# A change to a kernel

A Trainium2 kernel in raw Bass. Each change is traced through the code before it is run; then its result is given, and at the end why.

## The inputs

From the reference program:

~~~python
D_MODEL = 2048
BATCH = 1
SEQ = 256
DEPTH = 1
DEC_BATCH = 8
DEC_SEQ = 1
PAST_LEN = 1024
PAGE_SIZE = 128
A_HEADS = 8
A_DH = 128
A_W = A_HEADS * A_DH
MOBA_BLOCK = 256
MOBA_TOPK = 3
MOBA_Q_CHUNK = 32
T5_BUCKETS = 32
T5_MAX_DIST = 128
R_HEADS = 4
R_DK = 256
R_DV = 256
R_KW = R_HEADS * R_DK
R_VW = R_HEADS * R_DV
RET_CHUNK = 128
RET_ROPE_BASE = 10000.0
M_HEADS = 4
M_DH = 256
M_W = M_HEADS * M_DH
N_MEM = 256
D_FF = 5632
EPS = 1e-6
NEG_INF = -1e30
IN_SECTIONS = (A_W, A_W, A_W, R_KW, R_KW, R_VW, R_VW, M_W)
SPLIT_POINTS = tuple(int(s) for s in np.cumsum(IN_SECTIONS)[:-1])
IN_COLS = int(sum(IN_SECTIONS))
kernel_name = "hybrid_moba_retention_memory_decoder_step"
_drawn_inputs = setup_inputs
def setup_inputs(seed: int = 0) -> dict:
    key = jax.random.key(seed)
    ks = iter(jax.random.split(key, 48))
    n_pages = PAST_LEN // PAGE_SIZE
    used = DEC_BATCH * n_pages
    n_pool = used + used // 4
    def nrm(shape, scale):
        return jax.random.normal(next(ks), shape, jnp.float32) * scale
    def gain(shape):
        return 1.0 + nrm(shape, 0.05)
    page_table = jax.random.permutation(next(ks), n_pool)[:used].reshape(DEC_BATCH, n_pages).astype(jnp.int32)
    return {
        "x_prompt": nrm((BATCH, SEQ, D_MODEL), 1.0),
        "x_sample": nrm((DEC_BATCH, DEC_SEQ, D_MODEL), 1.0),
        "mem_prompt": nrm((BATCH, N_MEM, D_MODEL), 1.0),
        "cache_k": nrm((DEPTH, n_pool, PAGE_SIZE, A_HEADS, A_DH), 1.0),
        "cache_v": nrm((DEPTH, n_pool, PAGE_SIZE, A_HEADS, A_DH), 1.0),
        "cache_mem_k": nrm((DEPTH, DEC_BATCH, N_MEM, M_HEADS, M_DH), 1.0),
        "cache_mem_v": nrm((DEPTH, DEC_BATCH, N_MEM, M_HEADS, M_DH), 1.0),
        "state_ret": nrm((DEPTH, DEC_BATCH, R_HEADS, R_DK, R_DV), 0.1),
        "page_table": page_table,
        "t5_table": nrm((T5_BUCKETS, A_HEADS), 0.5),
        "ffn1_norm": gain((DEPTH, D_MODEL)),
        "ffn1_w1": nrm((DEPTH, D_MODEL, D_FF), D_MODEL ** -0.5),
        "ffn1_w3": nrm((DEPTH, D_MODEL, D_FF), D_MODEL ** -0.5),
        "ffn1_w2": nrm((DEPTH, D_FF, D_MODEL), D_FF ** -0.5),
        "mix_norm": gain((DEPTH, D_MODEL)),
        "mem_norm": gain((DEPTH, D_MODEL)),
        "w_in": nrm((DEPTH, D_MODEL, IN_COLS), D_MODEL ** -0.5),
        "w_mem_kv": nrm((DEPTH, D_MODEL, 2 * M_W), D_MODEL ** -0.5),
        "w_gate": nrm((DEPTH, D_MODEL, 3 * D_MODEL), D_MODEL ** -0.5),
        "b_gate": nrm((DEPTH, 3 * D_MODEL), 0.1),
        "w_br_moba": nrm((DEPTH, A_W, D_MODEL), A_W ** -0.5),
        "w_br_ret": nrm((DEPTH, R_VW, D_MODEL), R_VW ** -0.5),
        "w_br_mem": nrm((DEPTH, M_W, D_MODEL), M_W ** -0.5),
        "w_out": nrm((DEPTH, D_MODEL, D_MODEL), D_MODEL ** -0.5),
        "ffn2_norm": gain((DEPTH, D_MODEL)),
        "ffn2_w1": nrm((DEPTH, D_MODEL, D_FF), D_MODEL ** -0.5),
        "ffn2_w3": nrm((DEPTH, D_MODEL, D_FF), D_MODEL ** -0.5),
        "ffn2_w2": nrm((DEPTH, D_FF, D_MODEL), D_FF ** -0.5),
        "final_norm": gain((D_MODEL,)),
    }
def setup_inputs(seed=0):
    import zlib
    import numpy as np
    out = dict(_drawn_inputs(seed))
    spreads = {}
    factors = {'b_gate': 4.43, 'ffn2_norm': 3.003}
    for name, (base, spread) in spreads.items():
        noise = np.random.default_rng([zlib.crc32(name.encode()), seed]).standard_normal(out[name].shape)
        drawn = base * np.exp(spread * noise) if base else spread * noise
        out[name] = jnp.asarray(drawn.astype(out[name].dtype))
    for name, factor in factors.items():
        out[name] = (out[name] * factor).astype(out[name].dtype)
    return out
~~~

## The kernel

This version passes the check below. Parts that the changes do not touch are left out, as marked.

~~~python
import numpy as np
import concourse.bass as bass
import concourse.mybir as mybir
F32 = mybir.dt.float32
F32R = mybir.dt.float32r
I32 = mybir.dt.int32
ALU = mybir.AluOpType
ACT = mybir.ActivationFunctionType
AX = mybir.AxisListType
P = 128
D_MODEL, SEQ, DEC, PAST, PAGE = 2048, 256, 8, 1024, 128
A_HEADS, A_DH, MOBA_BLOCK, MOBA_TOPK, T5_BUCKETS, T5_MAX_DIST = 8, 128, 256, 3, 32, 128
R_HEADS, R_DK, R_DV, ROPE_BASE = 4, 256, 256, 10000.0
M_HEADS, M_DH, N_MEM = 4, 256, 256
BR_W = 1024
D_FF, EPS, NEG_INF = 5632, 1e-6, -1e30
N = SEQ + DEC
KT = D_MODEL // P
BT = BR_W // P
UK, UC = 8, 256
NPAGES = PAST // PAGE
N_BLOCKS = PAST // MOBA_BLOCK
HID = 16
FFN_BLOCKS = [(0, 16), (16, 16), (32, 12)]
B_MEM = 0
# ... lines 26 to 32 stand in the diff
B_END = B_FFN2 + FFN_BODIES
C_QA, C_QR, C_QM = 0, 3 * BR_W, 7 * BR_W
# ... lines 35 to 64 left out
def build(nc, d, o, sem, PS, block):
    base = -(-nc.sbuf_base // 64) * 64
    def at(name, shape, offset, dt=F32):
        return nc.alloc_sbuf_tensor_at(name, [P, *shape], dt, offset=base + offset)
    ROWT = N * 4
    A_X = 0
    A_H = A_X + KT * ROWT
    A_HID = A_H + 2 * KT * ROWT
    A_RAW = A_HID + 2 * HID * ROWT
    A_SPLIT = A_RAW + 4 * UK * UC * 4
    A_EV = A_SPLIT + 4 * UK * UC * 4
    A_SMALL = A_EV + 8 * ROWT
    A_MID = A_SMALL + 1856
    xT = at("xT", [KT, N], A_X)
    hH = at("hH", [KT, N], A_H, F32R)
    hL = at("hL", [KT, N], A_H + KT * ROWT, F32R)
# ... lines 81 to 85 left out
    EV = at("EV", [8, N], A_EV)
    off = A_SMALL
    def small(name, shape, dt=F32):
# ... lines 89 to 96 left out
    ptab = small("ptab", [DEC * NPAGES], I32)
# ... lines 98 to 102 left out
    MX = small("MX", [2, 2, 2])
    G_FFN1, G_MIX, G_MEM, G_FFN2, G_FINAL, G_BIAS = 0, 16, 32, 48, 64, 80
# ... lines 105 to 113 left out
    T8 = BT * ROWT
    HB = A_HID + 2 * BT * ROWT
    orH = at("orH", [BT, N], A_HID, F32R)
    orL = at("orL", [BT, N], A_HID + T8, F32R)
# ... lines 118 to 131 left out
    orS2 = at("orS2", [BT, DEC], HB + 2 * ROWT + 64 + 4096 + 8192 + 256)
    state = [at("state0", [R_HEADS, 2, R_DV], A_MID + 3 * T8),
# ... lines 134 to 158 stand in the diff
    qmS = at("qmS", [BR_W], A_MID + T8 + 16384)
    kvM = at("kvM", [4, BR_W], A_MID + T8)
# ... lines 161 to 167 stand in the diff
    t5row = at("t5row", [2 * SEQ], A_EV + 5184)
    def dec_tiles(kind, where, pages, heads):
# ... lines 170 to 182 left out
    DA = dec_tiles("A", DEC_A, NPAGES, A_HEADS)
# ... lines 184 to 190 stand in the diff
    silu_ready, prod_ready, hid_hi = sem("silu_ready"), sem("prod_ready"), sem("hid_hi")
    sig_ready, merge_step = sem("sig_ready"), sem("merge_step")
    rot_step = sem("rot_step")
# ... lines 194 to 201 stand in the diff
    stored = sem("stored")
    kept = sem("kept")
    turned, turn_out = sem("turned"), sem("turn_out")
    att_ps, att_sb, o_ps, o_sq, ms_ps, ms_ev, r_done, kd_ready, s_ps, s_out = map(sem, (
# ... lines 206 to 210 left out
    s_scaled, s_new, s_read, s_back, os_out = sem("s_scaled"), sem("s_new"), sem("s_read"), [
        sem(f"s_back{p}") for p in range(2)], sem("os_out")
    a_s, a_p, a_max, a_exp, a_norm, a_pt, a_ptc, a_o, a_hi, a_lo = map(sem, (
        "a_s", "a_p", "a_max", "a_exp", "a_norm", "a_pt", "a_ptc", "a_o", "a_hi", "a_lo"))
    bias_in = [sem(f"bias_in{p}") for p in range(2)]
    t5_ps, t5_ready = sem("t5_ps"), sem("t5_ready")
    kv_full = [sem(f"kv_full{s}") for s in range(4)]
    kv_used = [sem(f"kv_used{s}") for s in range(4)]
    qb_in = [sem(f"qb_in{s}") for s in range(2)]
    kq_ready = sem("kq_ready")
    gate_ps, sum_ps, d_sb, d_exp, d_max, d_maxall, d_logit = map(sem, (
# ... lines 222 to 228 stand in the diff
        turns.append((name, srcs, rows, width, dest))
# ... lines 230 to 244 left out
    def turn_samples(name, src, dest):
        for g in range(2):
            turn(name, [(src[:, 4 * g + k, SEQ:N], k) for k in range(4)], DEC, P,
                 dest[g * 512:(g + 1) * 512])
# ... lines 249 to 252 left out
    class RowDest:
        def __init__(self, t, *ix):
            self.t, self.ix = t, ix
# ... lines 256 to 267 stand in the diff
    for tt in range(2):
# ... lines 269 to 276 left out
    def turns_until(name):
        return turns_of(name)[-1][0] + 1
    def pe_turns(pe, name):
        for q, (_, srcs, rows_out, width, _) in turns_of(name):
            if q >= 2:
                pe.wait_ge(turn_out, q - 1)
            for src, block in srcs:
                n = src.shape[0]
                last = nc.tensor.transpose(PS[0:rows_out, q % 2, block * width:(block + 1) * width],
                                           src, ident[0:n, 0:n])
            last.then_inc(turned, 1)
    def act_turns(act, name):
        for q, (_, srcs, rows_out, width, dest) in turns_of(name):
            act.wait_ge(turned, q + 1)
            nc.scalar.activation(dest, PS[0:rows_out, q % 2, 0:len(srcs) * width].rearrange(
                "p (a c) -> p a c", a=len(srcs)), ACT.Copy).then_inc(turn_out, 1)
    def wait_count(eng, s, n):
        if not (isinstance(n, int) and n <= 0):
            eng.wait_ge(s, n)
    def first_apart(eng, n, body):
# ... lines 297 to 305 stand in the diff
        for c in range(2):
            for u in range(4):
                sp_unit(sp, B, c, u, W[(u % 2) * UK * P:(u % 2 + 1) * UK * P,
                                       bass.ds(col + 512 * c + UC * (u // 2), UC)])
    def sp_ffn(sp, B0, w1, w3, w2):
        B = B0
        for t0, n in FFN_BLOCKS:
# ... lines 313 to 319 left out
            nk = n // 2
            with sp.Fori(0, 2) as i:
                for c in range(2):
                    for u in range(4):
                        k0 = t0 + (u % 2) * nk
# ... lines 325 to 342 stand in the diff
            act.wait_ge(unit_used, 8 * B + 4 * c + u - 1)
        nc.scalar.activation(splitH[:, u % 2, 0:nk, :], raw[:, u, 0:nk, :], ACT.Copy).then_inc(hi_ready, 1)
    def dve_split(dve, B, c, u, nk=UK):
# ... lines 346 to 348 left out
    def split_body(split, eng, B, evac, nks=(8, 8, 8, 8), last=False):
        for c in range(2):
            split(eng, B, c, 2, nks[2])
            split(eng, B, c, 3, nks[3])
            if not (last and c == 1):
                nB, n_c = (B, 1) if c == 0 else (B + 1, 0)
                split(eng, nB, n_c, 0)
                split(eng, nB, n_c, 1)
            evac(B, c)
    def pe_unit(pe, B, c, u, rhs, tiles, n, start, stop):
        H, L = rhs
# ... lines 360 to 372 left out
    def pe_drained(pe, B):
        pe.wait_ge(set_free[0], B)
        pe.wait_ge(set_free[1], B)
    def pe_wide(pe, B, rhs, n=N, nk=UK):
        for c in range(2):
            pe_step_free(pe, B, c)
            for u in range(4):
                pe_unit(pe, B, c, u, rhs, range((u % 2) * nk, (u % 2 + 1) * nk), n, u % 2 == 0, u % 2 == 1)
    def pe_ffn(pe, B0):
        B = B0
        for _, n in FFN_BLOCKS:
# ... lines 384 to 387 left out
            pe_drained(pe, B)
# ... lines 389 to 405 stand in the diff
        def evac(B, c):
# ... lines 407 to 435 left out
        B, ups = B0, which * FFN_UPS
        on_act = split is act_split
        for blk, (_, n) in enumerate(FFN_BLOCKS):
# ... lines 439 to 454 left out
        src, n, _ = norm_args(name)
# ... lines 456 to 464 left out
        _, n, _ = norm_args(name)
# ... lines 466 to 476 left out
    def dve_norm(dve, link, name, out=None):
        src, n, g = norm_args(name)
# ... lines 479 to 632 left out
    class Kind:
        def __init__(self, name, heads, dt, et, causal, qT, kT, vtok, oH, oL, scale, q0):
            self.name, self.heads, self.dt, self.et, self.causal = name, heads, dt, et, causal
            self.qT, self.kT, self.vtok, self.oH, self.oL, self.scale = qT, kT, vtok, oH, oL, scale
# ... lines 637 to 644 stand in the diff
            if q >= 2:
                pe.wait_ge(a_p, q - 1)
# ... lines 647 to 755 left out
    class Decode:
        def __init__(self, name, pages, heads, kv, qB, t, qscr, base, scale, oT, oL):
            self.name, self.pages, self.heads, self.kv, self.qB, self.t = name, pages, heads, kv, qB, t
# ... lines 759 to 773 stand in the diff
                    n = p * K.pages + g
# ... lines 775 to 801 stand in the diff
                    ).then_inc(kv_used[s], 1)
    def dve_softmax(dve, link, K):
        t = K.t
        w = DEC * K.heads
        S, L = t["S"], t["L"]
# ... lines 807 to 811 left out
                nc.vector.tensor_copy(t["gate"][:, :, n, :], g2[:, :, n, 0, :])
            link(nc.vector.tensor_copy(t["excl"][:, :, 0, :], g2[:, :, 0, 1, :]))
            for n in range(N_BLOCKS):
                last = nc.vector.tensor_tensor(t["gate"][:, :, n, :], t["gate"][:, :, n, :], g2[:, :, n, 1, :], ALU.add)
# ... lines 816 to 823 left out
                    link(nc.vector.tensor_tensor(dst, t["gate"][:, :, m, :], t["gate"][:, :, n, :],
                                                 ALU.is_ge if m < n else ALU.is_gt))
# ... lines 826 to 865 left out
    def act_softmax(act, K):
        act.wait_ge(d_logit, K.q + 1)
        last = nc.scalar.activation(K.t["L"][:, :, :, :], K.t["L"][:, :, :, :], ACT.Exp)
        if K.name == "A":
            last = nc.scalar.activation(K.t["eo"][:, :, :], K.t["om"][:, :, :], ACT.Exp)
        last.then_inc(d_exp, 1)
    def pool_softmax(pool, K):
        pool.wait_ge(d_max, K.q + 1)
        nc.gpsimd.partition_all_reduce(K.t["mx"][:, :, :].rearrange("p b h -> p (b h)"),
                                       K.t["mp"][:, :, :].rearrange("p b h -> p (b h)"), P,
                                       bass.bass_isa.ReduceOp.max).then_inc(d_maxall, 1)
# ... lines 877 to 884 stand in the diff
                             K.t["S"][:, :, :, :].rearrange("p b g h -> p (b g h)"), start=True, stop=True
# ... lines 886 to 889 left out
    def pe_values(pe, K):
        pe.wait_ge(d_prob, K.q + 1)
        def body(i):
# ... lines 893 to 906 left out
    def dve_values(dve, K):
        s = (2 * K.pages - 1) % 4
        with dve.Fori(0, DEC // 2) as i:
            for p in range(2):
                n = K.base + DEC * K.pages + (p + 1) * K.pages - 1
# ... lines 912 to 920 stand in the diff
            link(nc.vector.tensor_tensor(t["o2"][:, :, :], vaS[:, :, :], t["eo"][:, :, :].rearrange("p b h -> p h b"),
# ... lines 922 to 928 stand in the diff
            d4 = dst[:, 4 * c:4 * c + 4, :]
            n = d4.shape[-1]
            nc.scalar.activation(d4, PS[:, 4 * c:4 * c + 4, 0:n], ACT.Copy).then_inc(set_free[c], 1)
        return evac
# ... lines 933 to 938 left out
    def rotate_evac(dve, link, dst, scale):
        def evac(B, c):
# ... lines 941 to 943 left out
            for h in range(2):
# ... lines 945 to 953 left out
                if h == 0:
# ... lines 955 to 1007 stand in the diff
            first_apart(eng, 4, body)
# ... lines 1009 to 1017 left out
    def _(sp):
# ... lines 1019 to 1023 left out
        sp.dma_start(xtok[:, :, :], d["x_prompt"].rearrange("(t p) c -> p t c", p=P)).then_inc(x_in, 16)
        sp.dma_start(stok[0:DEC, :], d["x_sample"]).then_inc(x_in, 16)
        sp_wide(sp, 0, d["w_mem_kv"], 0)
        sp_wide(sp, 1, d["w_mem_kv"], BR_W)
# ... lines 1028 to 1036 stand in the diff
        sp_ffn(sp, B_FFN2, d["ffn2_w1"], d["ffn2_w3"], d["ffn2_w2"])
        y0 = turns_of("y")[0][0]
        sp.wait_ge(turn_out, y0 + 8)
        sp.dma_start(o["y_prompt"].rearrange("(t p) c -> p t c", p=P), ytok[:, :, :]).then_inc(y_sent, 16)
# ... lines 1041 to 1044 left out
    def _(pool):
# ... lines 1046 to 1050 left out
        pool.dma_start(o["mem_v_prompt"].rearrange("(t p) c -> p t c", p=P), mvTok0[:, :, :]).then_inc(stored, 16)
        pool.dma_start(scratch["mv"].rearrange("(t p) c -> p t c", p=P), mvTok0[:, :, :]).then_inc(kept, 16)
# ... lines 1053 to 1059 stand in the diff
        pool.dma_start(decay[:, :, :], d["decay"]).then_inc(decay_in, 16)
        pool.wait_ge(turn_out, turns_until("r"))
        pool.dma_start(scratch["vr"], vrS[0:DEC, :]).then_inc(kept, 16)
# ... lines 1063 to 1069 left out
        pool.wait_ge(r_done, R_HEADS)
        pool_states(pool)
# ... lines 1072 to 1084 stand in the diff
        pool.dma_start(o["k_sample"], rows[0:DEC, 0, :]).then_inc(stored, 16)
        pool.dma_start(o["v_sample"], rows[0:DEC, 1, :]).then_inc(stored, 16)
# ... lines 1087 to 1113 stand in the diff
        pe.wait_ge(gain_in, 96)
# ... lines 1115 to 1131 left out
        pe_drained(pe, B_IN)
        pe_norm(pe, "mix")
        pe.wait_ge(norm_done, 3)
        with pe.Fori(0, 4) as i:
            pe_wide(pe, i + B_IN_R, (hH, hL))
        pe_drained(pe, B_IN_A)
        pe_turns(pe, "r")
        pe.wait_ge(turn_out, turns_until("r"))
        pe_retention(pe)
        pe.wait_ge(s_out, R_HEADS)
        pe_states(pe)
        pe.wait_ge(samp_sq, 1)
        for et in range(2):
            last = nc.tensor.matmul(PS[:, 5, 0:R_HEADS * DEC], ones[:, :],
# ... lines 1146 to 1154 stand in the diff
            nc.tensor.matmul(PS[:, 2, A_HEADS * g:A_HEADS * (g + 1)], bkd[0:T5_BUCKETS, g * P:(g + 1) * P],
                             t5w[0:T5_BUCKETS, :], start=True, stop=True)
        nc.tensor.matmul(PS[:, 2, 64:64 + A_HEADS], ones[0:1, :], t5w[0:1, :],
# ... lines 1158 to 1183 stand in the diff
        pe_norm(pe, "ffn2")
# ... lines 1185 to 1191 left out
    def _(act):
# ... lines 1193 to 1214 left out
        act.wait_ge(kept, 48)
        act_retention(act)
        act_states(act)
# ... lines 1218 to 1238 stand in the diff
        act.wait_ge(set_free[1], B_FFN2)
# ... lines 1240 to 1246 left out
    def _(dve):
        link = Link(dve, dve_link)
# ... lines 1249 to 1284 left out
        link(nc.vector.tensor_tensor(orS2[:, :, :], orS2[:, :, :], grT[:, :, SEQ:N], ALU.mult))
# ... lines 1286 to 1323 stand in the diff
        dve.wait_ge(set_free[1], B_FFN2)
# ... lines 1325 to 1361 left out
        PS = ctx.enter_context(nc.psum_tensor("PS", [P, 8, 512], F32))
# ... lines 1363 to 1366 left out
~~~

## The check

Each version is built for the chip and then run in the instruction-level simulator with its race detector on. The run must end, and the outputs must be finite and agree with the reference within bounds. A version can fail by a data race, a semaphore race, a deadlock, NaN or inf, wrong values, a read of memory that it has not written, or a refusal by the build. The simulator fills memory that was never written with NaN and refuses most reads of bytes that still belong to an earlier tile.

## Change 1, to the kernel above

~~~diff
--- before.py
+++ after.py
@@ -26,7 +26,7 @@
 B_FFN1 = B_MEM + 2
 FFN_BODIES = sum(n // 4 + 2 for _, n in FFN_BLOCKS)
 B_IN = B_FFN1 + FFN_BODIES
-B_IN_R, B_IN_A, B_IN_M = B_IN, B_IN + 4, B_IN + 7
+B_IN_R, B_IN_M, B_IN_A = B_IN, B_IN + 4, B_IN + 5
 B_GATE = B_IN + 8
 B_OUT = B_GATE + 12
 B_FFN2 = B_OUT + 2
@@ -134,25 +134,25 @@
              at("state1", [R_HEADS, 2, R_DV], A_MID + 4 * T8 + 8192)]
     sqb = at("sqb", [2, 2, SEQ], A_EV)
     attb = at("attb", [2, 2, SEQ], A_EV + 4096)
-    oaH = at("oaH", [BT, N], HB, F32R)
-    oaL = at("oaL", [BT, N], HB + T8, F32R)
+    oaH = at("oaH", [BT, N], A_MID + 34816, F32R)
+    oaL = at("oaL", [BT, N], A_MID + 34816 + T8, F32R)
     qaT = at("qaT", [BT, N], A_MID)
     kaT = at("kaT", [BT, N], A_MID + T8)
     vaT = at("vaT", [BT, N], A_MID + 2 * T8)
     vaTok = at("vaTok", [2, BR_W], A_MID + 3 * T8)
-    rows = at("rows", [3, BR_W], A_MID + 3 * T8 + 8192)
+    rows = at("rows", [3, BR_W], A_X)
     kaTok = at("kaTok", [2, BR_W], A_EV)
-    bias = at("bias", [2, 2, SEQ], A_MID + 3 * T8 + 8192 + 12288)
-    AD = A_MID + 16384
+    bias = at("bias", [2, 2, SEQ], A_X + 12288)
+    vaS = at("vaS", [BT, DEC], A_MID + 4 * T8)
+    own = at("own", [BT, DEC], A_MID + 4 * T8 + 256)
+    biasD = at("biasD", [NPAGES, A_HEADS], A_MID + 4 * T8 + 512)
     kvA = at("kvA", [4, BR_W], A_MID)
-    qBA = at("qBA", [2, BR_W], AD)
-    SMALL_D = A_MID + 3 * T8 + 8192 + 12288
-    vaS = at("vaS", [BT, DEC], SMALL_D + 4096)
-    own = at("own", [BT, DEC], SMALL_D + 4352)
-    biasD = at("biasD", [NPAGES, A_HEADS], SMALL_D + 4608)
-    DEC_A = A_MID + 3 * T8
-    omH = at("omH", [BT, N], A_MID + 2 * KT * ROWT, F32R)
-    omL = at("omL", [BT, N], A_MID + 2 * KT * ROWT + T8, F32R)
+    qBA = at("qBA", [2, BR_W], A_MID + 16384)
+    DEC_A = A_MID + 24576
+    Sb = at("Sb", [2, NPAGES, A_HEADS], A_EV + 4 * ROWT)
+    accT = at("accT", [KT, N], A_X)
+    omH = at("omH", [BT, N], HB, F32R)
+    omL = at("omL", [BT, N], HB + T8, F32R)
     qmT = at("qmT", [BT, N], A_MID)
     mkT = at("mkT", [BT, N_MEM], A_MID + T8)
     mvTok = at("mvTok", [2, BR_W], A_MID + T8 + 8192)
@@ -161,7 +161,7 @@
     qBM = at("qBM", [2, BR_W], A_MID)
     mgH = at("mgH", [KT, N], A_MID, F32R)
     mgL = at("mgL", [KT, N], A_MID + KT * ROWT, F32R)
-    assert A_MID + 3 * KT * ROWT <= nc.sbuf_usable_end - base
+    assert A_MID + 34816 + 2 * T8 <= nc.sbuf_usable_end - base
     t5w = at("t5w", [A_HEADS], A_EV)
     bkp = at("bkp", [SEQ], A_EV + 64)
     bkd = at("bkd", [PAST], A_EV + 1088)
@@ -184,7 +184,7 @@
     DM = dec_tiles("M", A_EV, 2, M_HEADS)
     scratch = {n: nc.dram_tensor(f"scratch_{n}", list(s), F32, kind="Internal").ap() for n, s in {
         "t5": (A_HEADS, P, 2 * SEQ), "qa": (DEC, BR_W), "vr": (DEC, BR_W), "qm": (DEC, BR_W),
-        "mkT": (P, BT * N_MEM), "mv": (N_MEM, BR_W)}.items()}
+        "mkT": (P, BT * N_MEM), "mv": (N_MEM, BR_W), "x": (P, KT * N)}.items()}
     raw_full = [sem(f"raw_full{u}") for u in range(4)]
     hi_ready, split_ready, unit_used = sem("hi_ready"), sem("split_ready"), sem("unit_used")
     set_free = [sem(f"set_free{c}") for c in range(2)]
@@ -194,8 +194,6 @@
     sq_ready, sq_used, ms_ready, sqrt_ready, norm_rows, norm_hi, norm_done = map(sem, (
         "sq_ready", "sq_used", "ms_ready", "sqrt_ready", "norm_rows", "norm_hi", "norm_done"))
     dve_link = sem("dve_link")
-    ms_in = sem("ms_in")
-    act_link = sem("act_link")
     x_in, mem_in, gain_in, ident_in, rot_in, decay_in, t5_in, pt_in = map(sem, (
         "x_in", "mem_in", "gain_in", "ident_in", "rot_in", "decay_in", "t5_in", "pt_in"))
     ones_set, mk_in = sem("ones_set"), sem("mk_in")
@@ -222,7 +220,8 @@
         "gate_ps", "sum_ps", "d_sb", "d_exp", "d_max", "d_maxall", "d_logit"))
     own_ready, r_all_done, samp_sq, samp_ms, samp_var, samp_sqrt, m_done, a_done = map(sem, (
         "own_ready", "r_all_done", "samp_sq", "samp_ms", "samp_var", "samp_sqrt", "m_done", "a_done"))
-    d_prob, d_o, d_os = sem("d_prob"), sem("d_o"), sem("d_os")
+    d_prob, d_os = sem("d_prob"), sem("d_os")
+    s_in_place, os_copied, x_kept, x_back = sem("s_in_place"), sem("os_copied"), sem("x_kept"), sem("x_back")
     y_sent = sem("y_sent")
     turns = []
     def turn(name, srcs, rows, width, dest):
@@ -256,12 +255,12 @@
         def __getitem__(self, cols):
             return self.t[(slice(0, DEC), *self.ix, cols)].rearrange("p (a c) -> p a c", a=4)
     turn_samples("r", vrT, RowDest(vrS))
+    turn_samples("m", qmT, RowDest(qmS))
     turn_tokens("a", vaT, vaTok)
     turn_tokens("a", kaT, kaTok)
     turn_samples("a", kaT, RowDest(rows, 0))
     turn_samples("a", vaT, RowDest(rows, 1))
     turn_samples("a", qaT, RowDest(rows, 2))
-    turn_samples("m", qmT, RowDest(qmS))
     ytok = at("ytok", [2, D_MODEL], A_MID)
     ystok = at("ystok", [D_MODEL], A_MID + 16384)
     yT = at("yT", [KT, N], A_HID)
@@ -297,9 +296,13 @@
         body(0)
         with eng.Fori(1, n) as i:
             body(i)
-    def sp_unit(sp, B, c, u, src):
+    def sp_unit_free(sp, B, c, u):
         if not (isinstance(B, int) and B == 0 and c == 0):
             sp.wait_ge(split_ready, 8 * B + 4 * c + u - 3)
+    def sp_unit(sp, B, c, u, src):
+        sp_unit_free(sp, B, c, u)
+        sp_unit_load(sp, u, src)
+    def sp_unit_load(sp, u, src):
         nk = src.shape[0] // P
         sp.dma_start(raw[:, u, 0:nk, :], src.rearrange("(k p) c -> p k c", p=P)).then_inc(raw_full[u], 16)
     def sp_wide(sp, B, W, col):
@@ -325,18 +328,56 @@
                         sp_unit(sp, i + B, c, u, w2[k0 * P:(k0 + nk) * P,
                                                     bass.ds(i * 1024 + (512 * c + UC * (u // 2)), UC)])
             B += 2
+    BRANCHES = [("w_br_ret", 1, (orH, orL)), ("w_br_mem", 2, (omH, omL)), ("w_br_moba", 0, (oaH, oaL))]
+    def sp_gate_unit(sp, r, i, c, u):
+        sp_unit_free(sp, i + (B_GATE + 4 * r), c, u)
+        sp_gate_load(sp, r, i, c, u)
+    def sp_gate_load(sp, r, i, c, u):
+        name, section, _ = BRANCHES[r]
+        col = i * 2 * UC + UC * c
+        if u < 2:
+            src = d["w_gate"][u * UK * P:(u + 1) * UK * P, bass.ds(col + section * D_MODEL, UC)]
+        else:
+            src = d[name][(u - 2) * 4 * P:(u - 1) * 4 * P, bass.ds(col, UC)]
+        sp_unit_load(sp, u, src)
+    def sp_page_number(sp, i, c, g):
+        return sp.value_load(ptab[0:1, bass.ds(i * 2 * NPAGES + (c * NPAGES + g), 1)],
+                             min_val=0, max_val=d["cache_k"].shape[0] - 1)
+    def sp_page(sp, values, page, i4, c, g):
+        s = g % 4
+        n0 = DKA.base // 4 + values * DEC * NPAGES // 4
+        sp.wait_ge(kv_used[s], i4 + (n0 + 2 * c + g // 4))
+        sp.dma_start(kvA[:, s, :], d["cache_v" if values else "cache_k"][bass.ds(page, 1), :, :].rearrange(
+            "a p c -> (a p) c")).then_inc(kv_full[s], 16)
     def sp_gates(sp):
-        with sp.Fori(0, 4) as i:
-            for s in range(6):
-                b, c, br = s // 2, s % 2, s % 3
-                col = i * 512 + UC * (s // 3)
+        for u in range(4):
+            sp_gate_unit(sp, 0, 0, 0, u)
+        sp.wait_ge(kept, 96)
+        sp.wait_ge(a_lo, A_HEADS + M_HEADS)
+        for r in range(2):
+            def body(i):
+                i4 = i * 4 if isinstance(i, int) else sp.snap(i * 4)
+                for c in range(2):
+                    if r == 0:
+                        sp.wait_ge(kv_used[3], i4 + (DKA.base // 4 + 2 * c - 2))
+                        sp.dma_start(qBA[:, c, :], scratch["qa"][bass.ds(i * 2 + c, 1), :].to_broadcast(
+                            [P, BR_W])).then_inc(qb_in[c], 16)
+                    for u in range(4):
+                        nr, ni, nc_ = (r, i, 1) if c == 0 else (r + 1, 0, 0) if isinstance(i, int) else (r, i + 1, 0)
+                        sp_unit_free(sp, ni + (B_GATE + 4 * nr), nc_, u)
+                        pages = [sp_page_number(sp, i, c, 2 * u + j) for j in range(2)]
+                        sp_gate_load(sp, nr, ni, nc_, u)
+                        sp_page(sp, r, pages[0], i4, c, 2 * u)
+                        sp_page(sp, r, pages[1], i4, c, 2 * u + 1)
+            with sp.Fori(0, 3) as i:
+                body(i)
+            body(3)
+        for u in range(4):
+            sp_gate_unit(sp, 2, 0, 1, u)
+        with sp.Fori(1, 4) as i:
+            for c in range(2):
                 for u in range(4):
-                    if u < 2:
-                        src = d["w_gate"][u * UK * P:(u + 1) * UK * P, bass.ds(col + br * D_MODEL, UC)]
-                    else:
-                        src = d[("w_br_moba", "w_br_ret", "w_br_mem")[br]][
-                            (u - 2) * 4 * P:(u - 1) * 4 * P, bass.ds(col, UC)]
-                    sp_unit(sp, i * 3 + (B_GATE + b), c, u, src)
+                    sp_gate_unit(sp, 2, i, c, u)
     def act_split(act, B, c, u, nk=UK):
         act.wait_ge(raw_full[u], 32 * B + 16 * (c + 1))
         if not (isinstance(B, int) and B == 0 and c == 0 and u < 2):
@@ -389,17 +430,33 @@
             with pe.Fori(0, 2) as i:
                 pe_wide(pe, i + B, (hidH, hidL), nk=n // 2)
             B += 2
-    def pe_gates(pe):
+    def pe_gates(pe, r):
         with pe.Fori(0, 4) as i:
-            for s in range(6):
-                B, c = i * 3 + (B_GATE + s // 2), s % 2
+            for c in range(2):
+                B = i + (B_GATE + 4 * r)
                 pe_step_free(pe, B, c)
-                o_br = ((oaH, oaL), (orH, orL), (omH, omL))[s % 3]
                 for u in range(4):
                     if u < 2:
                         pe_unit(pe, B, c, u, (hH, hL), range(u * UK, (u + 1) * UK), N, u == 0, u == 1)
                     else:
-                        pe_unit(pe, B, c, u, o_br, range((u - 2) * 4, (u - 1) * 4), N, u == 2, u == 3)
+                        if r == 1 and u == 2:
+                            pe.wait_ge(os_copied, i * 2 + (c + 1))
+                        pe_unit(pe, B, c, u, BRANCHES[r][2], range((u - 2) * 4, (u - 1) * 4), N, u == 2, u == 3)
+                    if r == 1 and u:
+                        if u == 1:
+                            pe.wait_ge(set_free[1 - c], B + c)
+                        for g in ((), (0, 1), (2, 3), (4, 5, 6, 7))[u]:
+                            pe_page(pe, i, c, g)
+    def pe_page(pe, i, c, g):
+        s = g % 4
+        n0 = DKA.base // 4 + DEC * NPAGES // 4
+        pe.wait_ge(kv_full[s], i * 64 + 16 * (n0 + 2 * c + g // 4 + 1))
+        for h in range(A_HEADS):
+            last = nc.tensor.matmul(
+                PS[:, 4 * (1 - c) + 3, h:h + 1], kvA[:, s, h * P:(h + 1) * P],
+                DA["L"][:, bass.ds(i * 2 + c, 1), g, h:h + 1].rearrange("p a h -> p (a h)"),
+                start=g == 0 and h == 0, stop=g == NPAGES - 1, skip_group_check=True)
+        last.then_inc(kv_used[s], 1)
     def step_made(eng, B, c):
         eng.wait_ge(unit_used, 8 * B + 4 * c + 4)
     def ffn_evac_act(act, up0, B0, i):
@@ -637,8 +694,8 @@
             self.q0 = q0
         def keys(self, it):
             return P * (it + 1) if self.causal else SEQ
-    KA = Kind("A", A_HEADS, 1, 1, True, qaT, kaT, vaTok, oaH, oaL, A_DH ** -0.5, 0)
-    KM = Kind("M", M_HEADS, 2, 2, False, qmT, mkT, mvTok, omH, omL, M_DH ** -0.5, A_HEADS)
+    KA = Kind("A", A_HEADS, 1, 1, True, qaT, kaT, vaTok, oaH, oaL, A_DH ** -0.5, M_HEADS)
+    KM = Kind("M", M_HEADS, 2, 2, False, qmT, mkT, mvTok, omH, omL, M_DH ** -0.5, 0)
     def pe_attend(pe, K):
         def scores(h):
             q = K.q0 + h
@@ -759,15 +816,15 @@
             self.qscr, self.base, self.scale, self.oH, self.oL = qscr, base, scale, oT, oL
             self.dh = BR_W // heads
             self.et = self.dh // P
-            self.q = 0 if name == "A" else 1
-    DKA = Decode("A", NPAGES, A_HEADS, kvA, qBA, DA, "qa", 0, A_DH ** -0.5, oaH, oaL)
-    DKM = Decode("M", 2, M_HEADS, kvM, qBM, DM, "qm", 2 * DEC * NPAGES, M_DH ** -0.5, omH, omL)
+            self.q = 1 if name == "A" else 0
+    DKM = Decode("M", 2, M_HEADS, kvM, qBM, DM, "qm", 0, M_DH ** -0.5, omH, omL)
+    DKA = Decode("A", NPAGES, A_HEADS, kvA, qBA, DA, "qa", 2 * DEC * 2, A_DH ** -0.5, oaH, oaL)
     def pool_decode(pool, K, values):
         def body(i):
             for p in range(2):
                 b = i * 2 + p
                 if not values:
-                    wait_count(pool, kq_ready, i * 2 * K.pages + K.q * DEC * NPAGES)
+                    wait_count(pool, kq_ready, i * 2 * K.pages)
                     pool.dma_start(K.qB[:, p, :], scratch[K.qscr][bass.ds(b, 1), :].to_broadcast([P, BR_W])
                                    ).then_inc(qb_in[p], 16)
                 for g in range(K.pages):
@@ -775,27 +832,21 @@
                     at_n = K.base + values * DEC * K.pages + n
                     s = n % 4
                     wait_count(pool, kv_used[s], i * (2 * K.pages // 4) + at_n // 4)
-                    if K.name == "A":
-                        page = pool.value_load(ptab[0:1, bass.ds(i * 2 * K.pages + n, 1)],
-                                               min_val=0, max_val=d["cache_k"].shape[0] - 1)
-                        src = d["cache_v" if values else "cache_k"][bass.ds(page, 1), :, :].rearrange(
-                            "a p c -> (a p) c")
-                    else:
-                        src = d["cache_mem_v" if values else "cache_mem_k"][
-                            bass.ds(b, 1), g * P:(g + 1) * P, :].rearrange("a p c -> (a p) c")
+                    src = d["cache_mem_v" if values else "cache_mem_k"][
+                        bass.ds(b, 1), g * P:(g + 1) * P, :].rearrange("a p c -> (a p) c")
                     pool.dma_start(K.kv[:, s, :], src).then_inc(kv_full[s], 16)
         first_apart(pool, DEC // 2, body)
     def dve_scores(dve, K):
         with dve.Fori(0, DEC // 2) as i:
             for p in range(2):
-                dve.wait_ge(qb_in[p], i * 16 + 64 * K.q + 16)
+                dve.wait_ge(qb_in[p], i * 16 + 16)
                 for g in range(K.pages):
                     n = p * K.pages + g
                     s = n % 4
                     dve.wait_ge(kv_full[s], i * (16 * (2 * K.pages // 4)) + 16 * ((K.base + n) // 4 + 1))
                     last = nc.vector.tensor_tensor(K.kv[:, s, :], K.kv[:, s, :], K.qB[:, p, :], ALU.mult)
                     last.then_inc(kq_ready, 1)
-                    dve.wait_ge(kq_ready, i * 2 * K.pages + (K.q * DEC * NPAGES + n + 1))
+                    dve.wait_ge(kq_ready, i * 2 * K.pages + (n + 1))
                     nc.vector.tensor_reduce(
                         K.t["S"][:, bass.ds(i * 2 + p, 1), g, :].rearrange("p a h -> p (a h)"),
                         K.kv[:, s, :].rearrange("p (h c) -> p h c", h=K.heads), AX.X, ALU.add
@@ -877,8 +928,7 @@
     def pe_softmax(pe, K):
         w = DEC * K.heads
         if K.name == "A":
-            for s in range(4):
-                pe.wait_ge(kv_used[s], (K.base + DEC * K.pages) // 4)
+            pe.wait_ge(s_in_place, DEC)
             nc.tensor.matmul(PS[:, 1, 0:w], ones[:, :], own[:, :, :].rearrange("p h b -> p (h b)"),
                              start=True, stop=True)
             nc.tensor.matmul(PS[:, 0, 0:DEC * K.pages * K.heads], ones[:, :],
@@ -912,9 +962,8 @@
                 dve.wait_ge(kv_used[n % 4], i * (2 * K.pages // 4) + (n // 4 + 1))
                 nc.vector.tensor_copy(K.t["oS"][:, :, bass.ds(i * 2 + p, 1)],
                                       PS[:, 4 + p, 0:BT].rearrange("p (a c) -> p a c", c=1)).then_inc(d_os, 1)
-    def dve_decode_out(dve, link, K):
+    def dve_decode_out(dve, link, K, done):
         t = K.t
-        dve.wait_ge(d_os, 8 * K.q + 8)
         o_s = t["oS"][:, :, :]
         if K.name == "A":
             link(nc.vector.tensor_tensor(t["eo"][:, :, :], t["eo"][:, :, :], t["x1"][:, :, :], ALU.mult))
@@ -922,7 +971,8 @@
                                          ALU.mult))
             link(nc.vector.tensor_tensor(o_s, o_s, t["o2"][:, :, :], ALU.add))
         link(nc.vector.tensor_copy(K.oH[:, :, SEQ:N], o_s))
-        link(nc.vector.tensor_tensor(K.oL[:, :, SEQ:N], o_s, K.oH[:, :, SEQ:N].bitcast(F32), ALU.subtract))
+        nc.vector.tensor_tensor(K.oL[:, :, SEQ:N], o_s, K.oH[:, :, SEQ:N].bitcast(F32),
+                                ALU.subtract).then_inc(done, 1)
     def copy_evac(eng, dst, sc=True):
         def evac(B, c):
             step_made(eng, B, c)
@@ -955,53 +1005,73 @@
                     link(last)
             last.then_inc(set_free[c], 1)
         return evac
-    def gate_evac_act(act, i, s):
+    def gate_evac_act(act, i, r):
         def evac(B, c):
             step_made(act, B, c)
             for m in range(2):
-                g = bass.ds(i * 4 + (G_BIAS + KT * (s % 3) + 2 * (s // 3) + m), 1)
+                g = bass.ds(i * 4 + (G_BIAS + KT * BRANCHES[r][1] + 2 * c + m), 1)
                 last = nc.scalar.activation(EV[:, 2 * c + m, :], PS[:, 4 * c + m, 0:N], ACT.Sigmoid,
                                             bias=gT[:, g])
             last.then_inc(sig_ready, 1)
         return evac
-    def gate_evac_dve(dve, i, s):
-        MS = 4
+    def gate_evac_dve(dve, i, r):
         def evac(B, c):
-            br, p = s % 3, s // 3
-            dve.wait_ge(sig_ready, i * 6 + (s + 1))
-            if br == 0:
-                wait_count(dve, merge_step, i * 2 * MS + MS * p)
-                nc.vector.tensor_tensor(EV[:, 4:6, :], EV[:, 2 * c:2 * c + 2, :],
-                                        PS[:, 4 * c + 2:4 * c + 4, 0:N], ALU.mult).then_inc(set_free[c], 1)
+            acc = accT[:, bass.ds(i * 4 + 2 * c, 2), :]
+            gate, proj = EV[:, 2 * c:2 * c + 2, :], PS[:, 4 * c + 2:4 * c + 4, 0:N]
+            dve.wait_ge(sig_ready, i * 2 + (8 * r + c + 1))
+            if r == 0:
+                nc.vector.tensor_tensor(acc, gate, proj, ALU.mult).then_inc(set_free[c], 1)
                 return
-            n = lambda k: i * 2 * MS + (MS * p + k)
-            if br == 2:
-                dve.wait_ge(merge_step, n(1))
-            nc.vector.tensor_tensor(EV[:, 6:8, :], EV[:, 2 * c:2 * c + 2, :],
-                                    PS[:, 4 * c + 2:4 * c + 4, 0:N], ALU.mult).then_inc(set_free[c], 1)
+            done = i * 2 + c if r == 1 else i * 6 + (8 + 3 * c)
+            wait_count(dve, merge_step, done)
+            nc.vector.tensor_tensor(EV[:, 6:8, :], gate, proj, ALU.mult).then_inc(set_free[c], 1)
             dve.wait_ge(set_free[c], B + 1)
-            if br == 1:
-                dve.wait_ge(set_free[1 - c], B + c)
-            nc.vector.tensor_tensor(EV[:, 4:6, :], EV[:, 4:6, :], EV[:, 6:8, :], ALU.add).then_inc(merge_step, 1)
-            if br == 2:
-                hi = mgH[:, bass.ds(i * 4 + 2 * p, 2), :]
-                dve.wait_ge(merge_step, n(2))
-                nc.vector.tensor_copy(hi, EV[:, 4:6, :]).then_inc(merge_step, 1)
-                dve.wait_ge(merge_step, n(3))
-                nc.vector.tensor_tensor(mgL[:, bass.ds(i * 4 + 2 * p, 2), :], EV[:, 4:6, :],
+            nc.vector.tensor_tensor(acc, acc, EV[:, 6:8, :], ALU.add).then_inc(merge_step, 1)
+            if r == 2:
+                hi = mgH[:, bass.ds(i * 4 + 2 * c, 2), :]
+                dve.wait_ge(merge_step, done + 1)
+                nc.vector.tensor_copy(hi, acc).then_inc(merge_step, 1)
+                dve.wait_ge(merge_step, done + 2)
+                nc.vector.tensor_tensor(mgL[:, bass.ds(i * 4 + 2 * c, 2), :], acc,
                                         hi.bitcast(F32), ALU.subtract).then_inc(merge_step, 1)
         return evac
-    def split_gates(split, eng):
+    def dve_page(dve, i, c, g):
+        s = g % 4
+        n0 = DKA.base // 4
+        if g == 0:
+            dve.wait_ge(qb_in[c], i * 16 + 16 * (DEC // 2 + 1))
+            wait_count(dve, s_in_place, i * 2 + (c - 1))
+        dve.wait_ge(kv_full[s], i * 64 + 16 * (n0 + 2 * c + g // 4 + 1))
+        for h in range(A_HEADS):
+            k = kvA[:, s, h * P:(h + 1) * P]
+            last = nc.vector.tensor_tensor_reduce(k, k, qBA[:, c, h * P:(h + 1) * P], 1.0, 0.0,
+                                                  ALU.mult, ALU.add, Sb[:, c, g, h:h + 1])
+        last.then_inc(kv_used[s], 1)
+        if g == NPAGES - 1:
+            dve.wait_ge(kv_used[s], i * 4 + (n0 + 2 * c + 2))
+            nc.vector.tensor_copy(DA["S"][:, bass.ds(i * 2 + c, 1), :, :], Sb[:, c:c + 1, :, :]
+                                  ).then_inc(s_in_place, 1)
+    def dve_sample_out(dve, i, c):
+        n0 = DKA.base // 4 + DEC * NPAGES // 4
+        dve.wait_ge(kv_used[3], i * 4 + (n0 + 2 * c + 2))
+        nc.vector.tensor_copy(DA["oS"][:, :, bass.ds(i * 2 + c, 1)],
+                              PS[:, 4 * (1 - c) + 3, 0:BT].rearrange("p (a c) -> p a c", c=1)
+                              ).then_inc(os_copied, 1)
+    def split_gates(split, eng, r):
+        on_act = split is act_split
         def body(i):
-            for s in range(6):
-                B, c = i * 3 + (B_GATE + s // 2), s % 2
-                split(eng, B, c, 2, 4)
-                split(eng, B, c, 3, 4)
+            B = i + (B_GATE + 4 * r)
+            for c in range(2):
                 nB, n_c = (B, 1) if c == 0 else (B + 1, 0)
-                split(eng, nB, n_c, 0)
-                split(eng, nB, n_c, 1)
-                (gate_evac_act if split is act_split else gate_evac_dve)(eng, i, s)(B, c)
-        if split is act_split:
+                for j, (b, cc, u, nk) in enumerate(((B, c, 2, 4), (B, c, 3, 4), (nB, n_c, 0, UK), (nB, n_c, 1, UK))):
+                    split(eng, b, cc, u, nk)
+                    if not on_act and r == 0:
+                        dve_page(eng, i, c, 2 * j)
+                        dve_page(eng, i, c, 2 * j + 1)
+                (gate_evac_act if on_act else gate_evac_dve)(eng, i, r)(B, c)
+                if not on_act and r == 1:
+                    dve_sample_out(eng, i, c)
+        if on_act or r == 2:
             with eng.Fori(0, 4) as i:
                 body(i)
         else:
@@ -1028,9 +1098,10 @@
         sp_ffn(sp, B_FFN1, d["ffn1_w1"], d["ffn1_w3"], d["ffn1_w2"])
         with sp.Fori(0, 4) as i:
             sp_wide(sp, i + B_IN_R, d["w_in"], i * BR_W + C_QR)
+        sp_wide(sp, B_IN_M, d["w_in"], C_QM)
         with sp.Fori(0, 3) as i:
             sp_wide(sp, i + B_IN_A, d["w_in"], i * BR_W + C_QA)
-        sp_wide(sp, B_IN_M, d["w_in"], C_QM)
+        sp.wait_ge(pt_in, 16)
         sp_gates(sp)
         with sp.Fori(0, 2) as i:
             sp_wide(sp, i + B_OUT, d["w_out"], i * BR_W)
@@ -1053,7 +1124,9 @@
         pool.dma_start(scratch["mkT"], mkT0[:, :, :].rearrange("p a c -> p (a c)")).then_inc(kept, 16)
         pool.wait_ge(kept, 32)
         pool.wait_ge(stored, 32)
-        pool.wait_ge(unit_used, 8 * B_IN)
+        pool.wait_ge(set_free[0], B_IN)
+        pool.wait_ge(set_free[1], B_IN)
+        pool.dma_start(scratch["x"], xT[:, :, :].rearrange("p a c -> p (a c)")).then_inc(x_kept, 16)
         pool.dma_start(cosT[:, :], d["cos"]).then_inc(rot_in, 16)
         pool.dma_start(sinT[:, :], d["sin"]).then_inc(rot_in, 16)
         pool.dma_start(kdecay[:, :, :], d["kdecay"]).then_inc(decay_in, 16)
@@ -1072,13 +1145,23 @@
         pool.wait_ge(s_back[0], 64)
         pool.wait_ge(s_back[1], 64)
         pool.wait_ge(r_all_done, 1)
+        pool.dma_start(mkT[:, :, :].rearrange("p a c -> p (a c)"), scratch["mkT"]).then_inc(mk_in, 16)
+        pool.dma_start(mvTok[:, :, :], scratch["mv"].rearrange("(t p) c -> p t c", p=P)).then_inc(mk_in, 16)
+        pool.wait_ge(turn_out, turns_until("m"))
+        pool.dma_start(scratch["qm"], qmS[0:DEC, :]).then_inc(kept, 16)
+        pool.wait_ge(kept, 64)
+        pool.wait_ge(a_lo, M_HEADS)
+        pool_decode(pool, DKM, 0)
+        pool_softmax(pool, DKM)
+        pool_decode(pool, DKM, 1)
+        pool.wait_ge(m_done, 1)
         pool.dma_start(t5w[0:T5_BUCKETS, :], d["t5_table"]).then_inc(t5_in, 16)
         pool.dma_start(bkp[0:T5_BUCKETS, :], d["bucket_prompt"]).then_inc(t5_in, 16)
         pool.dma_start(bkd[0:T5_BUCKETS, :], d["bucket_decode"]).then_inc(t5_in, 16)
         pool.wait_ge(t5_ready, 1)
         pool.dma_start(scratch["t5"], t5row[0:A_HEADS, :].unsqueeze(1).to_broadcast([A_HEADS, P, 2 * SEQ])
                        ).then_inc(kept, 16)
-        pool.wait_ge(kept, 64)
+        pool.wait_ge(kept, 80)
         pool.wait_ge(turn_out, turns_until("a"))
         pool.dma_start(o["v_prompt"].rearrange("(t p) c -> p t c", p=P), vaTok[:, :, :]).then_inc(stored, 16)
         pool.dma_start(o["k_prompt"].rearrange("(t p) c -> p t c", p=P), kaTok[:, :, :]).then_inc(stored, 16)
@@ -1087,27 +1170,17 @@
         pool.dma_start(scratch["qa"], rows[0:DEC, 2, :]).then_inc(kept, 16)
         for h in range(A_HEADS):
             if h >= 2:
-                pool.wait_ge(a_p, h - 1)
+                pool.wait_ge(a_p, M_HEADS + h - 1)
             for it in range(2):
                 diag = bass.AP(tensor=scratch["t5"].tensor, offset=h * P * 2 * SEQ + SEQ - 1 - it * P,
                                ap=[[2 * SEQ - 1, P], [1, SEQ]])
                 pool.dma_start(bias[:, h % 2, it, :], diag).then_inc(bias_in[h % 2], 16)
-        pool.wait_ge(kept, 80)
+        pool.wait_ge(kept, 96)
         pool.wait_ge(stored, 96)
-        pool.wait_ge(a_lo, A_HEADS)
-        pool_decode(pool, DKA, 0)
         pool_softmax(pool, DKA)
-        pool_decode(pool, DKA, 1)
-        pool.wait_ge(a_done, 1)
-        pool.dma_start(mkT[:, :, :].rearrange("p a c -> p (a c)"), scratch["mkT"]).then_inc(mk_in, 16)
-        pool.dma_start(mvTok[:, :, :], scratch["mv"].rearrange("(t p) c -> p t c", p=P)).then_inc(mk_in, 16)
-        pool.wait_ge(turn_out, turns_until("m"))
-        pool.dma_start(scratch["qm"], qmS[0:DEC, :]).then_inc(kept, 16)
-        pool.wait_ge(kept, 96)
-        pool.wait_ge(a_lo, A_HEADS + M_HEADS)
-        pool_decode(pool, DKM, 0)
-        pool_softmax(pool, DKM)
-        pool_decode(pool, DKM, 1)
+        pool.wait_ge(merge_step, 8 + 3 * 8)
+        pool.dma_start(xT[:, :, :].rearrange("p a c -> p (a c)"), scratch["x"]).then_inc(x_back, 16)
+        pool.wait_ge(x_back, 16)
     @block.tensor
     def _(pe):
         pe.wait_ge(ident_in, 16)
@@ -1146,9 +1219,19 @@
                                     orS2[:, et:BT:2, :], start=et == 0, stop=et == 1)
         last.then_inc(samp_ms, 1)
         pe.wait_ge(r_all_done, 1)
+        pe_wide(pe, B_IN_M, (hH, hL))
+        pe_drained(pe, B_IN_A)
+        pe_turns(pe, "m")
+        pe.wait_ge(turn_out, turns_until("m"))
+        pe.wait_ge(mk_in, 32)
+        pe_attend(pe, KM)
+        pe.wait_ge(a_lo, M_HEADS)
+        pe_softmax(pe, DKM)
+        pe_values(pe, DKM)
+        pe.wait_ge(m_done, 1)
         with pe.Fori(0, 3) as i:
             pe_wide(pe, i + B_IN_A, (hH, hL))
-        pe_drained(pe, B_IN_M)
+        pe_drained(pe, B_GATE)
         pe.wait_ge(t5_in, 48)
         nc.tensor.matmul(PS[0:A_HEADS, 3, 0:SEQ], t5w[0:T5_BUCKETS, :], bkp[0:T5_BUCKETS, :], start=True, stop=True)
         for g in range(NPAGES):
@@ -1158,26 +1241,18 @@
                          start=True, stop=True).then_inc(t5_ps, 1)
         pe_turns(pe, "a")
         pe.wait_ge(turn_out, turns_until("a"))
-        pe.wait_ge(t5_ready, 2)
+        pe.wait_ge(own_ready, 1)
         pe_attend(pe, KA)
-        pe.wait_ge(own_ready, 1)
-        pe.wait_ge(a_lo, A_HEADS)
+        pe.wait_ge(a_lo, M_HEADS + A_HEADS)
+        pe_gates(pe, 0)
+        pe_drained(pe, B_GATE + 4)
         pe_softmax(pe, DKA)
-        pe_values(pe, DKA)
+        pe.wait_ge(d_prob, 2)
+        pe_gates(pe, 1)
         pe.wait_ge(a_done, 1)
-        pe_wide(pe, B_IN_M, (hH, hL))
-        pe_drained(pe, B_GATE)
-        pe_turns(pe, "m")
-        pe.wait_ge(turn_out, turns_until("m"))
-        pe.wait_ge(mk_in, 32)
-        pe_attend(pe, KM)
-        pe.wait_ge(a_lo, A_HEADS + M_HEADS)
-        pe_softmax(pe, DKM)
-        pe_values(pe, DKM)
-        pe.wait_ge(m_done, 1)
-        pe_gates(pe)
+        pe_gates(pe, 2)
         pe_drained(pe, B_OUT)
-        pe.wait_ge(merge_step, 4 * KT // 2)
+        pe.wait_ge(merge_step, 8 + 3 * 8)
         with pe.Fori(0, 2) as i:
             pe_wide(pe, i + B_OUT, (mgH, mgL))
         pe_drained(pe, B_FFN2)
@@ -1218,21 +1293,24 @@
         act.wait_ge(samp_var, 1)
         nc.scalar.activation(rt[:, 0:R_HEADS * DEC], rs[:, 0:R_HEADS * DEC], ACT.Sqrt).then_inc(samp_sqrt, 1)
         act.wait_ge(r_all_done, 1)
-        split_body(act_split, act, B_IN_A, copy_evac(act, qaT))
-        split_body(act_split, act, B_IN_A + 1, copy_evac(act, kaT))
-        split_body(act_split, act, B_IN_A + 2, copy_evac(act, vaT))
-        act.wait_ge(s_back[0], 64)
-        act.wait_ge(s_back[1], 64)
-        act.wait_ge(kept, 64)
-        act_turns(act, "a")
-        act_attend(act, KA)
-        act_softmax(act, DKA)
-        act.wait_ge(a_done, 1)
         split_body(act_split, act, B_IN_M, copy_evac(act, qmT))
         act_turns(act, "m")
         act_attend(act, KM)
         act_softmax(act, DKM)
-        split_gates(act_split, act)
+        act.wait_ge(m_done, 1)
+        act.wait_ge(s_back[0], 64)
+        act.wait_ge(s_back[1], 64)
+        split_body(act_split, act, B_IN_A, copy_evac(act, qaT))
+        split_body(act_split, act, B_IN_A + 1, copy_evac(act, kaT))
+        split_body(act_split, act, B_IN_A + 2, copy_evac(act, vaT))
+        act.wait_ge(kept, 80)
+        act.wait_ge(x_kept, 16)
+        act_turns(act, "a")
+        act_attend(act, KA)
+        split_gates(act_split, act, 0)
+        act_softmax(act, DKA)
+        split_gates(act_split, act, 1)
+        split_gates(act_split, act, 2)
         with act.Fori(0, 2) as i:
             split_body(act_split, act, i + B_OUT, none)
         act.wait_ge(set_free[0], B_FFN2)
@@ -1286,38 +1364,38 @@
         link(nc.vector.tensor_copy(orH[:, :, SEQ:N], orS2[:, :, :]))
         nc.vector.tensor_tensor(orL[:, :, SEQ:N], orS2[:, :, :], orH[:, :, SEQ:N].bitcast(F32),
                                 ALU.subtract).then_inc(r_all_done, 1)
+        split_body(dve_split, dve, B_IN_M, none)
+        dve_attend(dve, link, KM)
+        dve_scores(dve, DKM)
+        for s in range(4):
+            dve.wait_ge(kv_used[s], DEC * 2 // 4)
+        dve_softmax(dve, link, DKM)
+        dve_values(dve, DKM)
+        dve.wait_ge(d_os, DEC)
+        dve_decode_out(dve, link, DKM, m_done)
         for k in range(3):
             split_body(dve_split, dve, B_IN_A + k, none)
         dve.wait_ge(t5_ps, 1)
         nc.vector.memset(t5row[0:A_HEADS, SEQ:2 * SEQ], NEG_INF)
         nc.vector.tensor_copy(biasD[:, :, :].rearrange("p g h -> p (g h)"), PS[:, 2, 0:64])
         nc.vector.tensor_copy(bias0[:, :], PS[:, 2, 64:64 + A_HEADS])
-        link(nc.vector.tensor_copy(t5row[0:A_HEADS, 0:SEQ], PS[0:A_HEADS, 3, 0:SEQ]))
-        nc.vector.tensor_copy(vaS[:, :, :], vaT[:, :, SEQ:N]).then_inc(t5_ready, 1)
+        nc.vector.tensor_copy(t5row[0:A_HEADS, 0:SEQ], PS[0:A_HEADS, 3, 0:SEQ]).then_inc(t5_ready, 1)
+        nc.vector.tensor_copy(vaS[:, :, :], vaT[:, :, SEQ:N])
         nc.vector.tensor_tensor(own[:, :, :], qaT[:, :, SEQ:N], kaT[:, :, SEQ:N], ALU.mult).then_inc(own_ready, 1)
-        dve.wait_ge(own_ready, 1)
-        nc.vector.tensor_copy(MX[:, 0, 0, :], own[:, 0, 0:2]).then_inc(t5_ready, 1)
-        dve.wait_ge(kept, 80)
+        dve.wait_ge(kept, 96)
         dve.wait_ge(stored, 96)
         dve_attend(dve, link, KA)
-        dve.wait_ge(kept, 80)
-        dve_scores(dve, DKA)
-        for s in range(4):
-            dve.wait_ge(kv_used[s], DEC * NPAGES // 4)
+        dve.wait_ge(x_kept, 16)
+        split_gates(dve_split, dve, 0)
+        dve.wait_ge(s_in_place, DEC)
         dve_softmax(dve, link, DKA)
-        dve_values(dve, DKA)
-        dve_decode_out(dve, link, DKA)
-        nc.vector.tensor_copy(MX[:, 0, 0, :], own[:, 0, 0:2]).then_inc(a_done, 1)
-        split_body(dve_split, dve, B_IN_M, none)
-        dve_attend(dve, link, KM)
-        dve_scores(dve, DKM)
-        for s in range(4):
-            dve.wait_ge(kv_used[s], (DKM.base + DEC * 2) // 4)
-        dve_softmax(dve, link, DKM)
-        dve_values(dve, DKM)
-        dve_decode_out(dve, link, DKM)
-        nc.vector.tensor_copy(MX[:, 0, 0, :], DM["oS"][:, 0, 0:2]).then_inc(m_done, 1)
-        split_gates(dve_split, dve)
+        nc.vector.memset(DA["oS"][:, :, :], 0.0).then_inc(os_copied, 1)
+        dve.wait_ge(os_copied, 1)
+        split_gates(dve_split, dve, 1)
+        dve.wait_ge(os_copied, DEC + 1)
+        dve_decode_out(dve, link, DKA, a_done)
+        split_gates(dve_split, dve, 2)
+        dve.wait_ge(x_back, 16)
         with dve.Fori(0, 2) as i:
             split_body(dve_split, dve, i + B_OUT, add_evac_dve(dve, i, 1.0))
         dve.wait_ge(set_free[0], B_FFN2)
~~~

### Trace

1. Hunks, in order.
- `B_IN_M = B_IN+4`, `B_IN_A = B_IN+5`: memory projection moves before MoBA.
- Layout: `oaH/oaL` to `A_MID+34816`; `rows`, `bias`, new `accT` onto `A_X`; `vaS/own/biasD` at `A_MID+4*T8`; `qBA`, `DEC_A` moved; new `Sb` at `A_EV+4*ROWT`; `omH/omL` to `HB`.
- Space assert changed; scratch `x` added.
- `ms_in`, `act_link`, `d_o` dropped; `s_in_place`, `os_copied`, `x_kept`, `x_back` added.
- Turn "m" moves before "a".
- `sp_unit` split; `sp_gates` also loads `qBA` and `kvA` pages (`kv_used`, `kv_full`, `qb_in`).
- `pe_gates(r)`; `pe_page` writes PSUM bank `4*(1-c)+3`.
- `q0`, `K.q`, `base` swapped: DKM base 0, DKA base 32.
- `pool_decode`, `dve_scores` serve M only; `pe_softmax` waits `s_in_place`; `dve_decode_out` increments `done`.
- Gate evacs accumulate in `accT`; new `dve_page`, `dve_sample_out`.
- SP, POOL, PE, ACT, DVE programs reordered; `xT` spilled and restored.

2. Space. ROWT=1056, T8=8448. New top: `A_MID+34816+16896 = A_MID+51712`, against 50688 before. A_MID = 16896+33792+33792+32768+32768+8448+1856 = 160320, so the top is 212032. The Trainium skill, "SBUF — State Buffer", gives about 208 KiB usable, 212992 bytes: 960 spare if `base` sits directly after the scratch. `vaS/own/biasD` span 33792..34560, below `oaH`. `kvA` 0..16384, `qBA` 16384..24576, `DEC_A` from 24576; the sizes in `dec_tiles` are left out.

3. Page ring counts. After M decode each `kv_used[s]` is 8 and each `kv_full[s]` is 128. `sp_page` r=0, i=0, c=0, g=0 waits `kv_used[0] >= 8`; `dve_page` waits `kv_full >= 16*9 = 144`. g=4 waits 9 and 160. Last, i=3, c=1, g=7: SP waits 12+8+2+1=23, DVE waits 192+16*12=384, `kv_used` ends at 24. For r=1, n0=24, `pe_page` first waits 400. These all agree. `qb_in[c]` is 64 after M; `dve_page` waits `i*16+80`. The `qBA` reload for i=1, c=0 waits `kv_used[3] >= 10`, the end of sample 0, the last reader of `qBA[:,0]`.

4. Is `kvA` free at SP's first page write? SP waits `kept >= 96` and `a_lo >= 12`. `kvA` covers `qaT` and most of `kaT`; `qBA` covers the tail of `kaT` and `vaT`. PE reads end with turns "a" and `pe_attend`; DVE's `vaS` copy precedes `own_ready`, which PE now waits on before attending. `kept`: 32, vr 48, qm 64, t5 80, qa 96, each stage waited in full by POOL. Closed by those two waits.

5. Deadlock SP against DVE, r=0. Unit number is 8B+4c+u. In step (i,c), SP slot u waits `split_ready >= next unit - 3`, the split of (B,c,u), loads the next unit u, then pages 2u, 2u+1. DVE order: split(c,2), pages 0,1; split(c,3), pages 2,3; split(next,0), pages 4,5; split(next,1), pages 6,7. SP u=0 and u=1 need splits from the previous step. u=2 needs split(c,2), then page 4 needs page 0 consumed, both earlier on DVE. u=3 likewise. No cycle forms.

6. Deadlock SP against PE, r=1. The last r=0 step loads (1,0,0) units. In r=1, SP pages 0..3 wait `kv_used >= 24`, met. SP u=2 needs split (B,0,2), done by DVE after softmax. Page 4 needs PE's page 0, issued after unit 1 and `set_free[1-c] >= B+c`. For c=1 that is the evac of (B,0). DVE reaches that evac after split(B,1,0) and (B,1,1), loaded at SP u=0,1 of the previous step; the evac needs PE units (B,0,*) and its pages 4..7. Page 6,7 need SP u=3 (split (B,0,3) done) and PE pages 2,3, which precede them. The chain resolves.

7. Bank `4*(1-c)+3`. In step (B,0), `pe_page` writes bank 7 after `set_free[1] >= B`, the evac that read banks 6,7. Which banks `pe_unit` writes for u=2,3 is left out; the evac reads `4c+2:4c+4` as the projection. In step (B,1), PE waits `os_copied >= i*2+2` before u=2: for i=0 that is memset (1) plus sample 0's copy (2), so bank 7 is read before overwriting. For c=0 the wait `i*2+1` covers the copy of sample `2i-1` from bank 3. `dve_sample_out` reads bank 7 after `kv_used[3] >= 26`, PE's page 7. At that time PE may run (B,1) u=0,1, on banks 4,5 if gate units keep to them. After r=1, PE waits `a_done`, behind `os_copied >= 9`. r=1's first bank-7 write follows `pe_drained` and `d_prob`.

8. Accumulation bits. Only g=0,h=0 starts. The Trainium skill, "PSUM — Partial Sum Buffer", states that a start clears the bits of the whole bank and later matmuls overwrite where the bit is clear, with disjoint columns required: columns h are disjoint. No other start lands in that bank until `os_copied`. Correct sums result.

9. `accT` over `rows` and `bias`. DVE waits `kept >= 96`, `stored >= 96`, `x_kept`, and bias reads sit in the attention phase that ends at `a_lo`. ACT writes `rows` after `x_kept >= 16`. POOL's DMA into `bias` follows `turn_out` of "a", which ACT increments after `x_kept`. The spill reads `xT` after `set_free >= B_IN`, the last FFN1 evac. `acc` written at r=0 is read at r=1; `set_free` reaches PE's drain, then `d_prob`, so it is ordered through DVE's wait on `sig_ready`. r=2's read follows `merge_step >= 8+...`.

10. `merge_step`: r=1 gives 8, r=2 gives 24, total 32. `done` for r=2: i=0,c=1 is 11, i=3,c=1 is 29. POOL restores `xT` at 32; DVE waits `x_back`. `mgH/mgL` cover `A_MID` 0..33792, including `DEC_A`; first write follows `sig_ready`, behind PE's wait on `a_done`. `oaH` at 34816 is clear of it.

11. `Sb` is bytes 4224..4736 of EV, slot 4, unused by the new evacs. It overlaps `kaTok` and `bkd`, whose readers end at `stored >= 96` and `t5_ps`. Reuse of `Sb[:,c]`: g=0 waits `s_in_place >= 2i+c-1`, the copy of sample `2i+c-2`. The copy waits `kv_used[3]` on the last reduce. `pe_softmax` writes banks 0,1 after `pe_drained(B_GATE+4)`. PE's r=1 units could overwrite those banks only after `d_prob >= 2`.

12. Removed waits. `d_os` for M is now `dve.wait_ge(d_os, DEC)`. The `t5` tiles in EV are loaded by POOL after `m_done`; DM lives in `A_EV` and is finished then. `t5row` memset precedes the `t5_ready` instruction on the in-order DVE queue; `own_ready` replaces `t5_ready >= 2` for banks 2,3. M attention tiles at `A_MID+T8` load after `s_back` and `r_all_done`. `omH` at `HB` follows `r_all_done`. `qmS` written by ACT after `r_all_done`; ACT reaches it without its own `s_back` wait, and `qmS` (24832..28928) overlaps `state0` from 25344; whether `act_states` or `r_all_done` covers `s_back` is left out. `qmT` at 0..8448 misses the state tiles.

13. Legality. `tensor_tensor_reduce` has SBUF operands from partition 0 and an fp32 accumulator. `value_load` on SP follows `pt_in`. `body` snaps `i*4`; two page registers are live, and register exhaustion cannot be judged from the printed lines; the Trainium skill does not say.

14. Weighing. No printed line yields a certain fault. The riskiest new access is `pe_page` borrowing bank `4*(1-c)+3`, closed by `pe.wait_ge(set_free[1 - c], B + c)` and `pe.wait_ge(os_copied, i * 2 + (c + 1))`. Open possibilities are the `qmS`/`state0` overlap, the thin space margin and registers. The forecast is a pass.

Verdict before the run: it passes the check (chance of passing: 57 in 100).

### Result

The version deadlocked.

~~~text
DeadlockException: Deadlock detected!
simulate(): machine quiescent with 15 timeline(s) still parked — deadlock:
  Core 0: PE waits for ACT, ACT waits for PE.
  The program has branches, so an instruction said to be still to come may never run.
  Core 0: PE is stuck at I-6807 (EventSemaphore, just before kernel.py:284): set_free0 (Sem107
~~~

## Why change 1 failed

Another version passed the same check. Against the failing version (the hunks that bear on the fault; 5 others are left out):

~~~diff
--- before.py
+++ after.py
@@ -1207,7 +1208,7 @@
         pe.wait_ge(norm_done, 3)
         with pe.Fori(0, 4) as i:
             pe_wide(pe, i + B_IN_R, (hH, hL))
-        pe_drained(pe, B_IN_A)
+        pe_drained(pe, B_IN_M)
         pe_turns(pe, "r")
         pe.wait_ge(turn_out, turns_until("r"))
         pe_retention(pe)
~~~

The cause is an unchanged line in the PE program: `pe_drained(pe, B_IN_A)`, right after the loop `pe_wide(pe, i + B_IN_R, (hH, hL))`. The rule comes from the code. Each body's evacuation adds one to `set_free[c]`, so `pe_drained(pe, B)` passes only once bodies 0 to B-1 are evacuated.

`FFN_BODIES` is 6+6+5 = 17, so `B_IN` is 19. The loop runs bodies 19 to 22 and leaves `set_free[0]` at 23. In the original kernel `B_IN_A` was `B_IN + 4` = 23, so the wait passed. The change makes it `B_IN + 5` = 24.

The 24th increment comes from ACT's `copy_evac(act, qmT)` for body `B_IN_M`. That needs `pe_wide(pe, B_IN_M, (hH, hL))`, which PE issues only after this wait, the "r" turns and retention. This matches the message: I-6807 is stuck on `set_free0`, and PE and ACT wait for each other. ACT's stuck line is not printed; it is likely the wait on `turned` for "r".

The repair, `pe_drained(pe, B_IN_M)`, waits for 23 and so cures the cycle. That edit alone: not run. A chip would hang too; the Trainium skill, "Debugging Trainium Hangs", names unsatisfiable semaphore waits as a cause of hangs.

The trace in hindsight. Step 1 recorded "`B_IN_M = B_IN+4`, `B_IN_A = B_IN+5`: memory projection moves before MoBA", and no later step returned to it. The trace assumed that every use of the two names had been updated with the reordering. Its deadlock checks, steps 5 and 6, covered only the gate phase.

The printed kernel shows `pe_drained(pe, B_IN_A)` directly after the four-trip `B_IN_R` loop, outside the diff. Listing each use of the name and putting in numbers gives a wait for 24 with 23 reachable. The change also adds a second `pe_drained(pe, B_IN_A)` after `pe_wide(pe, B_IN_M, (hH, hL))`; the same count on both sides of a new body cannot be right.

Step 14's "No printed line yields a certain fault" is false. Two smaller slips did not cause the fault. Step 1 lists `qBA` as moved, but it stays at `A_MID + 16384`. Step 6 says that the evacuation of (B,0) needs pages 4 to 7, but PE issues those after unit 3; on DVE it is `dve_sample_out`, not the evacuation, that waits for them. The sums in steps 2, 3, 10 and 11 recount correctly. The doubts left open, `qmS` over `state0`, the space margin and registers, are not what the message reports; whether the passing version keeps those lines cannot be read here, since five of its hunks are not printed.

To carry over. When a change gives a phase constant a new value, list every use of that name, unchanged lines included. For each wait built from it, check that the count can be reached by work issued before the wait.
